# A change to a kernel

A Trainium2 kernel in raw Bass. Each change is traced through the code before it is run; then its result is given, and at the end why.

## The inputs

From the reference program:

~~~python
D_MODEL = 2048
BATCH = 1
SEQ = 256
DEPTH = 1
SSM_WIDTH = D_MODEL // 2
SSM_GROUP = 16
SSM_GROUPS = SSM_WIDTH // SSM_GROUP
SSM_STATE = 64
ATTN_WIDTH = D_MODEL - SSM_WIDTH
HEAD_DIM = 128
N_HEADS = ATTN_WIDTH // HEAD_DIM
DILATED_BRANCHES = ((128, 1), (512, 4), (2048, 16))
FFN_HIDDEN = ((8 * D_MODEL + 3 * 256 - 1) // (3 * 256)) * 256
IN_PROJ_WIDTH = SSM_WIDTH + 3 * ATTN_WIDTH
N_MOD = 6
DT_MIN = 1e-3
DT_MAX = 1e-1
NORM_EPS = 1e-6
MASK_VALUE = -1e30
DEPTH_2 = 2
GRID_W = 64
CTX_LEN = 256
ROPE_THETA = 10000.0
Q_BLOCK = 128
LN_EPS = 1e-6
RMS_EPS = 1e-6
A_HEADS = 8
A_Q_LORA = 768
A_KV_LORA = 512
A_NOPE = 128
A_ROPE = 64
A_V = 128
A_SCALE = (A_NOPE + A_ROPE) ** -0.5
B_HEADS = 8
B_KV_HEADS = 2
B_GROUP = B_HEADS // B_KV_HEADS
B_HEAD_DIM = 128
B_SCALE = B_HEAD_DIM ** -0.5
A_WIDTH = A_HEADS * A_V
B_WIDTH = B_HEADS * B_HEAD_DIM
ATTN_WIDTH_2 = A_WIDTH + B_WIDTH
C_EXPAND = 2
C_WIDTH = C_EXPAND * D_MODEL
C_GROUPS = 16
N_EVEN = (DEPTH_2 + 1) // 2
def setup_inputs(seed=0):
    out = dict(first_inputs(seed))
    for name, value in second_inputs(seed + 1).items():
        if name != "x":
            out[name + "_2"] = value
    return out
def setup_inputs(seed=0):
    import zlib
    import numpy as np
    out = dict(_drawn_inputs(seed))
    spreads = {}
    factors = {'norm1_w': 8.0,
     'ssm_a_re': 64.0,
     'ssm_a_im': 64.0,
     'ssm_log_dt': 64.0,
     'ssm_b_re': 64.0,
     'ssm_b_im': 64.0,
     'ssm_c_re': 64.0,
     'ssm_c_im': 64.0,
     'q_norm_w': 8.0,
     'k_norm_w': 8.0,
     'norm2_w': 8.0,
     'ctx_2': 8.0,
     'c_ctx_2': 5.682,
     'ada_b_2': 8.0,
     'ln_b_2': 4.135,
     'w_in_attn_2': 3.416,
     'wq_b_2': 8.0,
     'q_lora_norm_2': 8.0,
     'kv_lora_norm_2': 8.0,
     'wkv_b_2': 5.081,
     'q_norm_b_2': 24.734,
     'k_norm_b_2': 26.119,
     'w_out_attn_2': 3.517}
    for name, (base, spread) in spreads.items():
        noise = np.random.default_rng([zlib.crc32(name.encode()), seed]).standard_normal(out[name].shape)
        drawn = base * np.exp(spread * noise) if base else spread * noise
        out[name] = __import__('jax').numpy.asarray(drawn.astype(out[name].dtype))
    for name, factor in factors.items():
        out[name] = (out[name] * factor).astype(out[name].dtype)
    return out
~~~

## The kernel

This version passes the check below. Parts that the changes do not touch are left out, as marked.

~~~python
from contextlib import ExitStack
import numpy as np
import concourse.bass as bass
from concourse import mybir
P = 128
D = 2048
S = 256
TT = S // P
KT = D // P
CW = 512
F32 = mybir.dt.float32
F32R = mybir.dt.float32r
# ... lines 13 to 16 left out
GROUPS, STATE, GCH = 64, 64, 16
PAIRS = GROUPS // 2
# ... lines 19 to 27 left out
RING = 8
SPLITS = 4
UPC = KT // 2
U_IN = 0
# ... lines 32 to 39 left out
COLS = {}
# ... lines 41 to 43 left out
    COLS[_n] = slice(_o, _o + _w)
    _o += _w
NCOLS = _o
# ... lines 47 to 54 left out
    def wait(self):
        if self.i is None:
            self.eng.wait_ge(self.sem, self.n)
        else:
            self.eng.wait_ge(self.sem, self.i * self.per + (self.n - self.lo * self.per))
# ... lines 60 to 65 left out
def program(nc, dram, out):
# ... lines 67 to 70 left out
            sem_names[name] = ctx.enter_context(nc.semaphore(name))
        return sem_names[name]
# ... lines 73 to 81 stand in the diff
    condz = sb(ctx, "cond_windows", [P, 2, KT, 35])
    sel = sb(ctx, "select", [P, 2, 8])
    powers = sb(ctx, "powers", [P, 2, CW])
    a1 = ExitStack()
    pre = sb(a1, "ssm_preparation", [P, 16 * CW])
    a1.close()
    hh = sb(ctx, "hh", [P, KT, S], F32R)
# ... lines 89 to 91 left out
    ident = sb(ctx, "ident", [P, P])
    ones = sb(ctx, "ones", [P, P])
    cols = sb(ctx, "cols", [P, NCOLS])
    cond = sb(ctx, "cond", [P, 48])
    modc = sb(ctx, "modc", [P, 192])
    modx = sb(ctx, "modx", [P, 32])
    mscalex = sb(ctx, "mscalex", [P, KT])
    mscale = sb(ctx, "mscale", [P, KT])
# ... lines 100 to 104 left out
    psum = ctx.enter_context(nc.psum_tensor("psum", [P, 8, CW], F32))
    h32 = sb(ctx, "h32", [P, 2, 2, S])
# ... lines 107 to 109 left out
    neg = sb(ctx, "neg", [P, TT])
# ... lines 111 to 113 left out
    d4 = sb(ctx, "skip_columns", [P, PAIRS])
    m = ExitStack()
# ... lines 116 to 122 stand in the diff
    s_hi, s_lo, s_mm = sem("unit_high"), sem("unit_low"), sem("unit_used")
    s_acc, s_red, s_mod = sem("ada_ops"), sem("ada_reduced"), sem("mod_ready")
    s_slot = [sem(f"ada_slot_landed{j}") for j in range(8)]
    s_zc, s_aused, s_condz, s_sel = sem("cond_windows_zero"), sem("ada_round_used"), sem("cond_windows_ready"), sem("select_ready")
    s_arow, s_atr, s_mcol = sem("ada_row"), sem("ada_row_turned"), sem("ada_columns")
    arow = h32[:].rearrange("p a b c -> p (a b c)")[:, 0:CW]
# ... lines 129 to 149 stand in the diff
        for k in range(kn):
            for ah, al, t, bank in tiles:
                o = psum[:, bank, 0:w]
                a = slice(t * P, t * P + P)
                h, lw = whi[:, u % SPLITS, k, 0:w], wlo[:, u % SPLITS, k, 0:w]
                nc.tensor.matmul(o, ah[:, kt + k, a], h, start=(kt + k == first_kt), stop=False)
                nc.tensor.matmul(o, ah[:, kt + k, a], lw, start=False, stop=False)
                ins = nc.tensor.matmul(o, al[:, kt + k, a], h, start=False, stop=(kt + k == last_kt))
# ... lines 158 to 166 stand in the diff
        ph = (m >= 64) + (m >= 160)
# ... lines 168 to 174 stand in the diff
            t = ffn_slots[:, b]
        return t, s_slot[b], 16 * ((0, 8, 20)[ph] + k // n + 1), (m - n) // 2 + 1 if k >= n else 0
    def slots_sp(sp, m0, m1):
        for m in range(m0, m1):
            pair, kt = PE_PAIRS[m // 16], m % 16
            w, c = (dram["w_ada"][0], pair) if pair < 12 else (dram["ada_w_2"][0], pair - 12)
            t, landed, _, used = slot(m)
            if used:
                sp.wait_ge(s_aused, used)
            sp.dma_start(t, w[kt * P:(kt + 1) * P, c * 1024:(c + 1) * 1024]).then_inc(landed, 16)
    def rounds_pe(pe, r0, r1):
        for r in range(r0, r1):
            n = r // 8
            st = next(k for k, (p0, np_, v) in enumerate(PE_SETS) if p0 <= n < p0 + np_)
            p0, np_, vectors = PE_SETS[st]
            if r == 8 * p0:
                if st == 0:
                    pe.wait_ge(s_condz, 4)
                elif SET_BANKS[st][0] == SET_BANKS[st - 1][1]:
                    pe.wait_ge(s_mcol, st)
                else:
                    pe.wait_ge(s_arow, st)
            pi = n - p0
            for e in range(2):
                _, landed, count, _ = slot(2 * r + e)
                pe.wait_ge(landed, count)
            for half in range(2):
                for e in range(2):
                    kt, g = (2 * r + e) % 16, 2 * half + e
                    ins = nc.tensor.matmul(psum[32 * g:32 * g + 32, SET_BANKS[st][0]],
                                           condz[:, vectors - 1, kt, 3 - pi:35 - pi],
                                           slot(2 * r + e)[0][:, half * CW:(half + 1) * CW], start=(pi == 0 and kt < 2),
                                           stop=(pi == np_ - 1 and kt >= 14), tile_position=(0, 32 * g))
            ins.then_inc(s_aused, 1)
    def set_rounds(st):
        return 8 * (PE_SETS[st][0] + PE_SETS[st][1])
    def set_row_act(act, st):
        act.wait_ge(s_aused, set_rounds(st))
        if st:
            act.wait_ge(s_atr, st)
        nc.scalar.copy(arow, psum[:, SET_BANKS[st][0]]).then_inc(s_arow, 1)
    def set_turn_pe(pe, st):
        pe.wait_ge(s_arow, st + 1)
        pe.wait_ge(s_sel, 1)
        if st:
            pe.wait_ge(s_mcol, st)
        np_, vectors = PE_SETS[st][1:]
        n = 4 * (vectors - 1) + np_
        o = psum[:, 7, 0:8 * n].rearrange("p (r c) -> p c r", c=8)
        for half in range(2):
            for j in range(4):
                ins = nc.tensor.matmul(o[:, 4 * half + j], arow[:, j * P:(j + 1) * P], sel[:, half, 0:n],
                                       start=True, stop=True)
        ins.then_inc(s_atr, 1)
# ... lines 229 to 234 stand in the diff
            nc.vector.tensor_tensor(modx[:], psum[:, 7, n:2 * n], bias, ALU.add)
        nc.vector.tensor_tensor(modc[:, c0:c0 + n], psum[:, 7, 0:n], bias, ALU.add).then_inc(s_mcol, 1)
# ... lines 237 to 246 left out
    def ada_load(sp, q, jj):
        src, c = ada_src(q)
# ... lines 249 to 255 stand in the diff
    acc = powers
    def ada_sum(dve, q, jj):
# ... lines 258 to 260 left out
        for kt in range(4 * jj, 4 * jj + 4):
            if kt % 2 == 0:
                dve.wait_ge(s_slot[4 + kt // 2 % 4], 16 * (20 + 2 * g + kt // 8 + 1))
            c0 = 0 if q < 24 else 16
# ... lines 265 to 281 left out
    def ada_store(dve, q):
        dve.wait_ge(s_red, dve_rank(q) + 2)
        bias = cols[:, COLS["bada"].start + 4 * q:COLS["bada"].start + 4 * q + 8]
        nc.vector.tensor_tensor(modc[:, 4 * q:4 * q + 8], psum[:, 6, 0:8], bias, ALU.add).then_inc(s_mod, 2)
    s_st, s_rs, s_xn = sem("norm_stats"), sem("norm_rstd"), sem("normed")
    s_tp, s_h32, s_hh, s_hl = sem("turned"), sem("turned32"), sem("turned_high"), sem("turned_low")
# ... lines 288 to 292 left out
    def norm_rest_dve(dve, ch, k, src, xn, rms):
# ... lines 294 to 306 left out
        for t in range(TT):
            if rms:
                ins = nc.vector.tensor_scalar(xn[:, t], src[:, t], rstd[:, t], None, ALU.mult)
            else:
                ins = nc.vector.tensor_scalar(xn[:, t], src[:, t], mv[:, t, 0:1], rstd[:, t], ALU.subtract, ALU.mult)
            ins.then_inc(s_xn, 1)
# ... lines 313 to 318 stand in the diff
            if 8 * k + r >= 2:
# ... lines 320 to 326 stand in the diff
    def turn_dve(dve, k, h32, scale, shift, r0=0, r1=8, banks=(4, 5)):
        for r in range(r0, r1):
            n = 8 * k + r
            dve.wait_ge(s_tp, n + 1)
# ... lines 331 to 348 stand in the diff
        for r in range(r0, r1):
# ... lines 350 to 364 left out
    def gate_act(act, k, row, bank=6, r0=0, r1=4):
        for r in range(r0, r1):
            act.wait_ge(s_grow, 4 * k + r + 1)
            nc.scalar.copy(row[:, r * CW:(r + 1) * CW], psum[:, bank]).then_inc(s_growc, 1)
    rawf = raw[:].rearrange("p a b c -> p (a b c)")
    arawf = araw[:].rearrange("p a b c -> p (a b c)")
    xn = xacc
    diag = h32[:].rearrange("p a b c -> p a (b c)")
# ... lines 373 to 381 stand in the diff
    kt4f = kt4[:].rearrange("p g n -> p (g n)")
# ... lines 383 to 385 left out
    ct = [v.rearrange("p (r g d c) -> p r g d c", r=2, g=16, d=4) for v in (xf, arawf)]
# ... lines 387 to 396 left out
    s_b, s_cpad, s_dist = sem("b_landed"), sem("c_landed"), sem("masks_landed")
    s_fun, s_arg = sem("ssm_functions"), sem("ssm_arguments")
    s_W, s_wt, s_bt4 = sem("W_ready"), sem("W_turned"), sem("bt4_ready")
    s_ktp, s_kt4, s_ktz, s_ct, s_d4 = sem("kt4_summed"), sem("kt4_ready"), sem("kt4_zero"), sem("ct_ready"), sem("skip_ready")
# ... lines 401 to 408 left out
    s_sg, s_gt, s_gy, s_gh, s_gl = (sem("glu_" + n) for n in ("sigmoid", "turned", "y", "high", "low"))
    s_chd, s_chp = sem("dve_chain"), sem("pool_chain")
    s_cneg = sem("c_negated")
# ... lines 412 to 418 left out
    def ssm_params_dve(dve, ch):
        V = nc.vector
        def tt(o, a, b, op):
            ch(V.tensor_tensor(o, a, b, op))
            ch.wait()
# ... lines 424 to 437 left out
        ch(V.scalar_tensor_tensor(out=r2, in0=r, scalar=-1.0, in1=r, op0=ALU.mult, op1=ALU.max))
# ... lines 439 to 441 left out
        ar, ai = apow[:, 0, :, 0], apow[:, 1, :, 0]
# ... lines 443 to 453 left out
        tt(t0, ai, are, ALU.mult)
        tt(t1, nr, aim, ALU.mult)
        tt(zi, t0, t1, ALU.subtract)
# ... lines 457 to 469 stand in the diff
            ta, tb = (pre[:, 3072 + 512 * q:3072 + 512 * q + PAIRS * n].rearrange("p (g j) -> p g j", g=PAIRS)
                      for q in range(2))
            tt(ta, pr, br, ALU.mult)
# ... lines 473 to 484 left out
        for e, j in enumerate((0, 7)):
# ... lines 486 to 522 stand in the diff
        act.wait_ge(s_arg, 1)
# ... lines 524 to 527 left out
    def bt4(pair, ri):
        n = 2 * (pair % 16) + ri
        if pair < 16:
            return proj[:, n // 16, 1024 + P * (n % 16):1024 + P * (n % 16) + P]
        if n < 16:
            return proj[:, n // 8, 3072 + P * (n % 8):3072 + P * (n % 8) + P]
        return bt_x[:, n - 16]
    def bt4_group(g):
        n = 4 * (g % 8)
        if g < 8:
            return proj[:, n // 16, 1024 + P * (n % 16):1024 + P * (n % 16) + CW]
        if n < 16:
# ... lines 540 to 563 stand in the diff
        act.wait_ge(s_ktp, b + 1)
        act.wait_ge(s_ktz, 1)
        for j in range(4):
            for i in range(j + 1):
                k = 32 * (3 - j + i)
                ins = nc.scalar.copy(kt4[32 * i:32 * i + 32, 16 * b:16 * b + 16, 32 * j:32 * j + 32],
                                     psum[k:k + 32, 4 + b].rearrange("p (g c) -> p g c", g=16))
        ins.then_inc(s_kt4, 1)
# ... lines 572 to 578 left out
    def u_turn_pe(pe, b):
# ... lines 580 to 582 left out
        else:
            pe.wait_ge(s_kt4, 2)
# ... lines 585 to 590 left out
    def u4_part(copy, b, pp):
        for i in range(4):
            src = psum[32 * pp:32 * pp + 32, 4:6].rearrange("p b (f m i) -> p b f m i", f=2, i=4)[:, :, :, :, i]
            ins = copy(u4(b)[32 * i:32 * i + 32, :, pp::4], src)
        return ins
    def u4_act(act, b):
        act.wait_ge(s_ut, b + 1)
        u4_part(nc.scalar.copy, b, 0)
        u4_part(nc.scalar.copy, b, 1).then_inc(s_u4a, 1)
# ... lines 600 to 603 left out
    def ends_pe(pe, b):
        pe.wait_ge(s_u4a, b + 1)
        pe.wait_ge(s_u4v, b + 1)
        if b == 0:
            pe.wait_ge(s_bt4, 16)
# ... lines 609 to 613 left out
    def ends_act(act, b):
        act.wait_ge(s_L, b + 1)
        for ri in range(2):
            nc.scalar.copy(hs[:, b, ri].rearrange("p (a g) m -> p a (g m)", a=2), psum[:, 4 + 2 * ri:6 + 2 * ri]).then_inc(s_H, 1)
    def scan(pool, ch, b):
        h = hs[:, b]
        hv = h.rearrange("p r g (c j) -> p r g c j", j=8)
# ... lines 621 to 626 stand in the diff
            ch(isa.tensor_tensor(o, a, b, op))
            ch.wait()
        def advance(e, prev, nxt, t0, t1, wide):
            ar = pw4[:, 0:1, g, 7 * e:7 * e + 1].rearrange("p r g j -> p r (g j)").broadcast_to([P, 2, 16])
            ai = aim2[:, e, :, g]
            if wide:
                ar, ai = ar.unsqueeze(3).broadcast_to([P, 2, 16, 8]), ai.unsqueeze(3).broadcast_to([P, 2, 16, 8])
# ... lines 634 to 654 left out
    def y_pe(pe, b):
        pe.wait_ge(s_H, 4)
        pe.wait_ge(s_ct, b + 1)
# ... lines 658 to 747 left out
    def a1_max_dve(dve, ch, h, i=None):
# ... lines 749 to 752 left out
        ch(nc.vector.scalar_tensor_tensor(out=prob.rearrange("p t s -> p (t s)"), in0=dist.rearrange("p t s -> p (t s)"),
                                          scalar=sl, in1=psum[:, 3], op0=ALU.mult, op1=ALU.add))
# ... lines 755 to 763 left out
    def a1_prob_dve(dve, ch, h, i=None):
# ... lines 765 to 776 left out
        for kt in range(2):
# ... lines 778 to 861 left out
    def pairs_sp(sp, u0, w, steps, i0=0, c0=0, peel=False):
# ... lines 863 to 899 left out
    def pairs_pe(pe, u0, steps, s_ev, b0=0, beside=None):
# ... lines 901 to 909 left out
        if beside:
            step(1)
# ... lines 912 to 931 stand in the diff
        multiply(pe, U_IN + n, lat(IN_BANK[o]), 2 * j, KT - 1)
    def glu_load(sp, n):
# ... lines 934 to 940 stand in the diff
                sp.dma_start(dist, dram["dist"].rearrange("(t p) s -> p t s", p=P)).then_inc(s_dist, 16)
                sp.dma_start(count, dram["count"].rearrange("(t p) s -> p t s", p=P)).then_inc(s_dist, 16)
        for n in range(8):
            glu_load(sp, n)
# ... lines 945 to 956 stand in the diff
            if n == 40:
# ... lines 958 to 1008 left out
        rounds_pe(pe, 47, 48)
# ... lines 1010 to 1026 stand in the diff
                act.wait_ge(s_y, 1)
                a1_square_act(act, 0, 0)
# ... lines 1029 to 1086 left out
        high(act, U_GLU + 6)
        high(act, U_GLU + 7)
# ... lines 1089 to 1099 stand in the diff
            if n == 42:
                a1_mean_dve(dve, 0)
            low(dve, U_IN + n)
# ... lines 1103 to 1136 left out
        low(dve, U_GLU + 6)
        low(dve, U_GLU + 7)
# ... lines 1139 to 1145 stand in the diff
            if n == 3:
                sp.wait_ge(s_pr, 8)
                sp.dma_start(x[:], dram["x"][0].rearrange("(t p) n -> p t n", p=P)).then_inc(s_x, 16)
            if n < 28:
                slots_sp(sp, 104 + 2 * n, 106 + 2 * n)
    def out_pe(pe):
        for n in range(4 * UPC):
# ... lines 1153 to 1160 left out
            if n in (3, 4, 6, 7):
# ... lines 1162 to 1168 stand in the diff
    def out_act(act):
        for n in range(4 * UPC):
            if n in (6, 7, 9, 10):
# ... lines 1172 to 1178 stand in the diff
        dve.wait_ge(s_growc, 4 if u0 == U_OUT else 12)
        dve.wait_ge(s_mm, at(u0 + UPC * (c + 1), UPC * per, i))
# ... lines 1181 to 1218 left out
    def hidden_sp(sp, H, c, q=None, perq=0, lo=0):
        n = 24 if not isinstance(c, int) or c > 0 else 16
        before = (c - 1) * CW if isinstance(c, int) else sp.snap((c - 1) * CW)
        for j in range(n):
            if j < 16:
                w, col = ((H.wg, H.gcol), (H.wu, H.ucol))[j // 8]
                src = w_rows(w, 2 * (j % 8), 2)[:, :, bass.ds(before + (CW + col), CW)]
# ... lines 1226 to 1239 left out
    def hidden_end_sp(sp, H):
        c = H.steps
        for jj in range(8):
            src = w_rows(H.wd, 4 * (c - 1) + 2 * (jj % 2), 2)[:, :, (jj // 2) * CW:(jj // 2 + 1) * CW]
            load(sp, H.u0 + 24 * c - 8 + jj, src)
    def hidden_turn_act(act, H, c, r):
        act.wait_ge(H.t, c * 2 + (r - 1))
        if r == 0:
            act.wait_ge(s_mm, H.used(c, -1))
        nc.scalar.copy(hidh[:, 2 * r:2 * r + 2], psum[:, 6].rearrange("p (a b) -> p a b", a=2)).then_inc(H.h, 1)
    def hidden_turn_dve(dve, H, c, r):
        dve.wait_ge(H.h, c * 2 + (r - 1))
        if r == 0:
            dve.wait_ge(s_mm, H.used(c, -1))
        nc.vector.tensor_tensor(hidl[:, 2 * r:2 * r + 2], psum[:, 6].rearrange("p (a b) -> p a b", a=2),
                                hidh[:, 2 * r:2 * r + 2].bitcast(F32), ALU.subtract).then_inc(H.l, 1)
    def hidden_silu_act(act, H, c):
        act.wait_ge(s_mm, H.used(c, 7))
# ... lines 1258 to 1260 left out
    def hidden_store_act(act, H, c, g):
# ... lines 1262 to 1264 left out
        nc.scalar.copy(dfts[:, 2 * g:2 * g + 2], psum[:, 2:4]).then_inc(H.v, 1)
    TURN_AT = {False: ((1, 6), (9, 14)), True: ((9, 13), (12, 16))}
    def hidden_act(act, H, c):
        first = isinstance(c, int) and c == 0
        for j in range(16 if first else 24):
# ... lines 1270 to 1275 left out
            if j == 11:
# ... lines 1277 to 1283 stand in the diff
            if not H.fourier and c == 10 and j in range(6, 21, 2):
                turn_act(act, 2, h32, ch_h, j // 2 - 3, j // 2 - 2)
# ... lines 1286 to 1298 left out
    def hidden_up_dve(dve, H, c):
        dve.wait_ge(s_mm, H.used(c, 15))
# ... lines 1301 to 1316 left out
    def hidden_add_dve(dve, H, c, n):
        dve.wait_ge(s_mm, H.used(c, 17 + 2 * n))
        o = xacc[:, :, n * CW:(n + 1) * CW]
        nc.vector.tensor_tensor(o, o, psum[:, BANK[n]:BANK[n] + 2], ALU.add).then_inc(H.dv, 1)
    def hidden_dve(dve, H, c, q=None, perq=0, lo=0):
        first, second = (isinstance(c, int) and c == v for v in (0, 1))
        n = 16 if first else 24
        for j in range(n):
            if not first:
# ... lines 1326 to 1334 left out
                if j == 19:
# ... lines 1336 to 1342 stand in the diff
                        gate_dve(dve, 1, 80, diag, 2 + (j - 15) // 2, 3 + (j - 15) // 2)
# ... lines 1344 to 1362 left out
    def hidden_end_dve(dve, H):
# ... lines 1364 to 1370 left out
        for jj in range(8):
            low(dve, H.u0 + 24 * c - 8 + jj)
            if jj in (4, 6):
                dve.wait_ge(s_mm, H.u0 + 24 * c - 8 + jj - 2)
                hidden_tail_add(dve, H, (jj - 4) // 2)
        for n in (2, 3):
            dve.wait_ge(s_mm, H.u0 + 24 * c - 8 + 2 * n + 2)
# ... lines 1378 to 1403 left out
        for half in range(2):
# ... lines 1405 to 1430 left out
        multiply(pe, tiles=[(hidh, hidl, t, BANK[n] + t) for t in range(TT)], kt=2 * (jj % 2), last_kt=3, **unit)
    def hidden_pe(pe, H, c, q=None, perq=0, lo=0):
        first = isinstance(c, int) and c == 0
        later = not isinstance(c, int) or c >= 2
        for j in range(16 if first else 24):
# ... lines 1436 to 1453 left out
            if not H.fourier and 1 <= c <= 8 and j % 6 == 5:
                r = 80 + 4 * (c - 1) + j // 6
# ... lines 1456 to 1462 stand in the diff
            if not H.fourier and c == 10 and j in range(2, 17, 2):
# ... lines 1464 to 1668 left out
        V = nc.vector
# ... lines 1670 to 1705 left out
        V = nc.vector
# ... lines 1707 to 1720 left out
        V = nc.vector
# ... lines 1722 to 1730 left out
    def rope(ch, v, heads, n, table, tmp, done=None):
        V = nc.vector
# ... lines 1733 to 1741 left out
        ins = V.tensor_tensor(v, v, t, ALU.add)
# ... lines 1743 to 1837 left out
        kn, w = pair_unit(s)
        if s < 6:
            src = w_rows(dram["wq_b_2"][0], s, 1)[:, :, 384 * i:384 * i + 384]
        elif s in (8, 9):
# ... lines 1842 to 1847 left out
        kn, w = pair_unit(s)
# ... lines 1849 to 1851 left out
        kn, w = pair_unit(s)
# ... lines 1853 to 1855 left out
        kn, w = pair_unit(s)
# ... lines 1857 to 1864 left out
        elif s in (8, 9):
# ... lines 1866 to 1923 left out
        for kt in range(4):
# ... lines 1925 to 1980 left out
        ins = nc.scalar.copy(qT2[:, 0], psum[:, 0, 0:S])
# ... lines 1982 to 2230 left out
        pairs_dve(dve, U_AOUT, 2, ch=ch, ch_per=2,
                  evac=lambda e, c, per, i: gated(e, ch, c, per, i, U_AOUT, x, x, ALPHA, s_aev, row3, tmp3))
# ... lines 2233 to 2245 left out
    def rest_pe(pe):
# ... lines 2247 to 2252 left out
        pe.wait_ge(s_hl, 40)
# ... lines 2254 to 2257 left out
    def _(sp):
# ... lines 2259 to 2270 stand in the diff
        ffn_steps(sp, lambda c, q, per, lo: hidden_sp(sp, ffn, c, q, per, lo))
# ... lines 2272 to 2275 left out
        ch = Chain(pool, s_chp)
# ... lines 2277 to 2294 left out
    def _(act):
        act.wait_ge(s_const, 16)
        nc.scalar.activation(cond[:], cols[:, 0:48], ACT.Silu).then_inc(s_sil, 1)
        act.wait_ge(s_zc, 1)
        for v, c in enumerate(("c", "c2")):
            nc.scalar.activation(condz[:, v, :, 3], cols[:, COLS[c]], ACT.Silu).then_inc(s_condz, 1)
# ... lines 2301 to 2315 stand in the diff
        out_act(act)
        turn_act(act, 1, h32, hh)
# ... lines 2318 to 2321 left out
    def _(dve):
        ch = Chain(dve, s_chd)
# ... lines 2324 to 2327 left out
        for half in range(2):
            rows = slice(64 * half, 64 * half + 64)
            ins = nc.vector.tensor_tensor(sel[rows, half], ident[rows, 64 * half:64 * half + 8],
                                          ident[rows, 64 * half + 32:64 * half + 40], ALU.add)
        ins.then_inc(s_sel, 1)
# ... lines 2333 to 2358 stand in the diff
        ch.wait()
        turn_dve(dve, 1, h32, mscale, modc[:, 48:64])
        ffn_steps(dve, lambda c, q, per, lo: hidden_dve(dve, ffn, c, q, per, lo))
        rest_dve(dve, ch)
    @block.tensor
# ... lines 2364 to 2381 stand in the diff
        turn_pe(pe, 1, xn, 1)
        pe.wait_ge(s_hl, 16)
# ... lines 2384 to 2443 left out
    dram = {k: nc.dram_tensor("in_" + k, v.shape, F32, kind="ExternalInput").ap() for k, v in arrays.items()}
# ... lines 2445 to 2448 left out
~~~

## The check

Each version is built for the chip and then run in the instruction-level simulator with its race detector on. The run must end, and the outputs must be finite and agree with the reference within bounds. A version can fail by a data race, a semaphore race, a deadlock, NaN or inf, wrong values, a read of memory that it has not written, or a refusal by the build. The simulator fills memory that was never written with NaN and refuses most reads of bytes that still belong to an earlier tile.

## Change 1, to the kernel above

~~~diff
--- before.py
+++ after.py
@@ -73,9 +73,6 @@
     def sb(stack, name, shape, dt=F32):
         return stack.enter_context(nc.sbuf_tensor(name, shape, dt))
     raw = sb(ctx, "raw", [P, RING, 2, CW])
-    a1 = ExitStack()
-    start_slots = sb(a1, "start_slots", [P, 8, 2 * CW])
-    a1.close()
     whi = sb(ctx, "whi", [P, SPLITS, 2, CW], F32R)
     wlo = sb(ctx, "wlo", [P, SPLITS, 2, CW], F32R)
     araw = sb(ctx, "araw", [P, 4, 2, CW])
@@ -116,7 +113,7 @@
     proj = sb(m, "proj", [P, TT, 4096])
     kt4 = sb(m, "kt4", [P, PAIRS, P])
     bt_x = sb(m, "bt_x", [P, 16, P])
-    ptmp = sb(m, "pool_scan_tmp", [P, 900])
+    ptmp = sb(m, "pool_scan_tmp", [P, 1024])
     m.close()
     row1 = proj[:, 1, 1024:3072]
     s_raw = [sem(f"raw_landed{j}") for j in range(RING)]
@@ -129,21 +126,27 @@
     block = ctx.enter_context(nc.Block())
     def w_rows(w, kt, kn):
         return w.rearrange("(k p) n -> p k n", p=P)[:, kt:kt + kn]
+    def landing(u):
+        return araw[:, u % 4] if u < RING else raw[:, u % RING]
     def load(sp, u, src, w=CW, per=0, i=None):
         kn = src.shape[1]
         if i is not None or u >= RING:
             sp.wait_ge(s_lo, at(u - RING + 1, per, i))
-        sp.dma_start(raw[:, u % RING, 0:kn, 0:w], src).then_inc(s_raw[u % RING], 16)
+        elif u >= 4:
+            sp.wait_ge(s_lo, u - 3)
+        if RING <= u < 2 * RING:
+            sp.wait_ge(s_aused, 29 + (u - RING) // 2)
+        sp.dma_start(landing(u)[:, 0:kn, 0:w], src).then_inc(s_raw[u % RING], 16)
     def high(act, u, w=CW, kn=2, per=0, i=None):
         act.wait_ge(s_raw[u % RING], 16 * (u // RING + 1) + (16 if u >= U_AIN + UPC else 0))
         if i is not None or u >= SPLITS:
             act.wait_ge(s_mm, at(u - SPLITS + 1, per, i))
-        nc.scalar.copy(whi[:, u % SPLITS, 0:kn, 0:w], raw[:, u % RING, 0:kn, 0:w]).then_inc(s_hi, 1)
+        nc.scalar.copy(whi[:, u % SPLITS, 0:kn, 0:w], landing(u)[:, 0:kn, 0:w]).then_inc(s_hi, 1)
     def low(dve, u, w=CW, kn=2, per=0, i=None):
         dve.wait_ge(s_hi, at(u + 1, per, i))
         if i is not None or u >= SPLITS:
             dve.wait_ge(s_mm, at(u - SPLITS + 1, per, i))
-        nc.vector.tensor_tensor(wlo[:, u % SPLITS, 0:kn, 0:w], raw[:, u % RING, 0:kn, 0:w],
+        nc.vector.tensor_tensor(wlo[:, u % SPLITS, 0:kn, 0:w], landing(u)[:, 0:kn, 0:w],
                                 whi[:, u % SPLITS, 0:kn, 0:w].bitcast(F32), ALU.subtract).then_inc(s_lo, 1)
     def multiply(pe, u, tiles, kt, last_kt, w=CW, kn=2, per=0, i=None, first_kt=0):
         pe.wait_ge(s_lo, at(u + 1, per, i))
@@ -158,9 +161,9 @@
         ins.then_inc(s_mm, 1)
     def lat(b0):
         return [(hh, hl, t, b0 + t) for t in range(TT)]
-    PE_PAIRS = (0, 1, 2, 3, 4, 5, 6, 7, 8, 9, 12, 13, 14, 15)
-    PE_SETS = ((0, 4, 1), (4, 2, 1), (6, 4, 1), (10, 4, 2))
-    SET_BANKS = ((6, 7), (6, 7), (6, 7), (7, 7))
+    PE_PAIRS = (1, 3, 0, 2, 4, 5, 6, 7, 8, 9, 12, 13, 14, 15)
+    PE_SETS = ((0, 2, 1), (2, 2, 1), (4, 2, 1), (6, 4, 1), (10, 4, 2))
+    SET_BANKS = ((6, 7), (6, 7), (6, 7), (6, 7), (7, 7))
     PHASES = ((0, 8), (64, 8), (160, 4))
     ADA_ROUNDS = 8 * len(PE_PAIRS)
     def slot(m):
@@ -168,7 +171,7 @@
         k, n = m - PHASES[ph][0], PHASES[ph][1]
         b = k % n
         if ph == 0:
-            t = start_slots[:, b]
+            t = raw[:, b].rearrange("p a b -> p (a b)")
         elif ph == 1:
             t = arawf[:, 1024 * b:1024 * b + 1024] if b < 4 else kt4f[:, 1024 * (b - 4):1024 * (b - 3)]
         else:
@@ -229,6 +232,14 @@
     def set_store_dve(dve, st):
         p0, np_, vectors = PE_SETS[st]
         c0, n = 8 * PE_PAIRS[p0], 8 * np_
+        if st < 2:
+            dve.wait_ge(s_atr, st + 1)
+            for r in range(2):
+                k = slice(c0 + 16 * r, c0 + 16 * r + 8)
+                bias = cols[:, COLS["bada"].start + c0 + 16 * r:COLS["bada"].start + c0 + 16 * r + 8]
+                ins = nc.vector.tensor_tensor(modc[:, k], psum[:, 7, 8 * r:8 * r + 8], bias, ALU.add)
+            ins.then_inc(s_mcol, 1)
+            return
         bias = cols[:, COLS["bada"].start + c0:COLS["bada"].start + c0 + n]
         dve.wait_ge(s_atr, st + 1)
         if vectors == 2:
@@ -249,7 +260,7 @@
         g = dve_rank(q)
         for n in (2 * jj, 2 * jj + 1):
             if g == 0 and n < 4:
-                sp.wait_ge(s_aused, set_rounds(2))
+                sp.wait_ge(s_aused, set_rounds(3))
             else:
                 sp.wait_ge(s_acc, 16 * g + 2 * (n - 3))
             sp.dma_start(araw[:, n % 4], src[:, 2 * n:2 * n + 2, c:c + CW]).then_inc(s_slot[4 + n % 4], 16)
@@ -313,6 +324,8 @@
     def norm_pool(pool, k):
         pool.wait_ge(s_st, k + 1)
         nc.gpsimd.tensor_tensor(rstd[:], ms[:], mhalf[:, 0:2].unsqueeze(2), ALU.pow).then_inc(s_rs, 1)
+    def turned(k, r):
+        return (r + 4) % 8 if k == 0 else r
     def turn_pe(pe, k, xn, kn, r0=0, r1=8, banks=(4, 5)):
         pe.wait_ge(s_xn, 2 * kn + 2)
         for r in range(r0, r1):
@@ -320,7 +333,7 @@
                 pe.wait_ge(s_h32, 8 * k + r - (banks[0] != banks[1]))
             for j in range(2):
                 for t in range(TT):
-                    kt = 2 * r + j
+                    kt = 2 * turned(k, r) + j
                     ins = nc.tensor.transpose(psum[:, banks[r % 2], j * S + t * P:j * S + t * P + P],
                                               xn[:, t, kt * P:(kt + 1) * P], ident[:])
             ins.then_inc(s_tp, 1)
@@ -331,18 +344,20 @@
             if n >= 2:
                 dve.wait_ge(s_hl, n - 1)
             for j in range(2):
-                kt = 2 * r + j
+                kt = 2 * turned(k, r) + j
                 ins = nc.vector.tensor_scalar(h32[:, r % 2, j], psum[:, banks[r % 2], j * S:(j + 1) * S],
                                               scale[:, kt:kt + 1], shift[:, kt:kt + 1], ALU.mult, ALU.add)
             ins.then_inc(s_h32, 1)
     def turn_act(act, k, h32, oh, r0=0, r1=8):
         for r in range(r0, r1):
             act.wait_ge(s_h32, 8 * k + r + 1)
-            nc.scalar.copy(oh[:, 2 * r:2 * r + 2], h32[:, r % 2]).then_inc(s_hh, 1)
+            kt = 2 * turned(k, r)
+            nc.scalar.copy(oh[:, kt:kt + 2], h32[:, r % 2]).then_inc(s_hh, 1)
     def turn_pool(pool, k, h32, oh, ol):
         for r in range(8):
             pool.wait_ge(s_hh, 8 * k + r + 1)
-            nc.gpsimd.tensor_tensor(ol[:, 2 * r:2 * r + 2], h32[:, r % 2], oh[:, 2 * r:2 * r + 2].bitcast(F32),
+            kt = 2 * turned(k, r)
+            nc.gpsimd.tensor_tensor(ol[:, kt:kt + 2], h32[:, r % 2], oh[:, kt:kt + 2].bitcast(F32),
                                     ALU.subtract).then_inc(s_hl, 1)
     s_diag, s_grow, s_growc = sem("gate_diag"), sem("gate_spread"), sem("gate_row")
     def gate_dve(dve, k, col0, diag, r0=0, r1=4):
@@ -373,9 +388,16 @@
     small = [pre[:, 32 * n:32 * n + 32] for n in range(24)]
     bpad = pre[:, 1024:3072].rearrange("p (r g c) -> p r g c", r=2, g=PAIRS)
     btmp = pre[:, 3072:4096].rearrange("p (g c) -> p g c", g=PAIRS)
-    cpad = pre[:, 4096:6144].rearrange("p (r g c) -> p r g c", r=2, g=PAIRS)
-    ctmp = pre[:, 6144:8192].rearrange("p (g d c) -> p g d c", g=16, d=4)
-    W = rawf.rearrange("p (r g i c) -> p r g i c", r=2, g=PAIRS, i=4)
+    wtmp = pre[:, 1024:2048].rearrange("p (g c) -> p g c", g=PAIRS)
+    cpad = proj[:, :, 0:1024].rearrange("p r (g c) -> p r g c", g=PAIRS)
+    ctmp = ptmp[:].rearrange("p (g d c) -> p g d c", g=8, d=4)
+    W = (proj[:, :, 1024:3072].rearrange("p t (g r i c) -> p t g r i c", g=8, r=2, i=4),
+         proj[:, :, 3072:4096].rearrange("p t (g r i c) -> p t g r i c", g=4, r=2, i=4),
+         bt_x[:].rearrange("p (t g r) (i c) -> p t g r i c", t=1, r=2, i=4))
+    def of_pairs(v, n):
+        t, g = ((2, 8), (2, 4), (1, 8))[n]
+        g0 = (0, 16, 24)[n]
+        return v[:, g0:g0 + t * g].rearrange("p (t g) c -> p t g c", t=t)
     powf = powers[:].rearrange("p a b -> p (a b)")
     apow = powf[:, 0:256].rearrange("p (r g j) -> p r g j", r=2, g=PAIRS)
     pw4 = powf[:, 256:768].rearrange("p (r g j) -> p r g j", r=2, g=PAIRS)
@@ -457,13 +479,13 @@
         tt(zi, zi, dn, ALU.mult)
         zrb, zib = (z.unsqueeze(2).broadcast_to([P, PAIRS, 2 * GCH]) for z in (zr, zi))
         dve.wait_ge(s_b, 16)
-        bbar = W[:, :, :, 3]
-        tt(bbar[:, 0], zrb, bpad[:, 0], ALU.mult)
-        tt(btmp, zib, bpad[:, 1], ALU.mult)
-        tt(bbar[:, 0], bbar[:, 0], btmp, ALU.subtract)
-        tt(bbar[:, 1], zrb, bpad[:, 1], ALU.mult)
-        tt(btmp, zib, bpad[:, 0], ALU.mult)
-        tt(bbar[:, 1], bbar[:, 1], btmp, ALU.add)
+        for r, (u, v, op) in enumerate(((0, 1, ALU.subtract), (1, 0, ALU.add))):
+            for n in range(3):
+                ch(V.tensor_tensor(W[n][:, :, :, r, 3], of_pairs(zrb, n), of_pairs(bpad[:, u], n), ALU.mult))
+            tt(btmp, zib, bpad[:, v], ALU.mult)
+            for n in range(3):
+                ch(V.tensor_tensor(W[n][:, :, :, r, 3], W[n][:, :, :, r, 3], of_pairs(btmp, n), op))
+            ch.wait()
         def double(pw, n):
             br, bi = (pw[:, q, :, n - 1:n].broadcast_to([P, PAIRS, n]) for q in range(2))
             pr, pi = pw[:, 0, :, 0:n], pw[:, 1, :, 0:n]
@@ -486,37 +508,46 @@
             ch(V.tensor_scalar(aim2[:, e, 1], pw4[:, 1, :, j], -1.0, None, ALU.mult))
             ch(V.tensor_copy(aim2[:, e, 0], pw4[:, 1, :, j]))
         ch.wait()
-    def windows_dve(dve, ch):
+    def windows_dve(dve, ch, i):
         V = nc.vector
-        br, bi = W[:, 0, :, 3], W[:, 1, :, 3]
-        for i in range(3):
-            ar, ai = (apow[:, q, :, 2 - i:3 - i].broadcast_to([P, PAIRS, 2 * GCH]) for q in range(2))
-            for q, (u, v, op) in enumerate(((br, bi, ALU.subtract), (bi, br, ALU.add))):
-                ch(V.tensor_tensor(W[:, q, :, i], ar, u, ALU.mult))
-                ch(V.tensor_tensor(btmp, ai, v, ALU.mult))
-                ch.wait()
-                ins = V.tensor_tensor(W[:, q, :, i], W[:, q, :, i], btmp, op)
+        ar, ai = (apow[:, q, :, 2 - i:3 - i].broadcast_to([P, PAIRS, 2 * GCH]) for q in range(2))
+        for q, op in enumerate((ALU.subtract, ALU.add)):
+            for n in range(3):
+                ch(V.tensor_tensor(W[n][:, :, :, q, i], of_pairs(ar, n), W[n][:, :, :, q, 3], ALU.mult))
+                ch(V.tensor_tensor(of_pairs(wtmp, n), of_pairs(ai, n), W[n][:, :, :, 1 - q, 3], ALU.mult))
+            ch.wait()
+            for n in range(3):
+                ins = V.tensor_tensor(W[n][:, :, :, q, i], W[n][:, :, :, q, i], of_pairs(wtmp, n), op)
                 ch(ins)
-                ch.wait()
-        V.tensor_copy(neg[:, 0:1], W[:, 0, 0, 0, 0:1]).then_inc(s_W, 1)
-    def reads_dve(dve, ch):
+            ch.wait()
+        if i == 2:
+            V.tensor_copy(neg[:, 0:1], neg[:, 1:2]).then_inc(s_W, 1)
+    def reads_dve(dve, ch, b, half):
         V = nc.vector
-        dve.wait_ge(s_cneg, 1)
-        dve.wait_ge(s_xn, 2)
-        for b in range(2):
-            g = slice(16 * b, 16 * b + 16)
-            ar, ai = (apow[:, q, g].unsqueeze(3).broadcast_to([P, 16, 4, 2 * GCH]) for q in range(2))
-            cr, cn = (cpad[:, q, g].unsqueeze(2).broadcast_to([P, 16, 4, 2 * GCH]) for q in range(2))
-            ch(V.tensor_tensor(ct[b][:, 0], ai, cn, ALU.mult))
-            ch(V.tensor_tensor(ctmp, ar, cr, ALU.mult))
+        if b == half == 0:
+            dve.wait_ge(s_cneg, 1)
+            dve.wait_ge(s_xn, 2)
+        if b and not half:
+            dve.wait_ge(s_lo, RING)
+        g = slice(16 * b + 8 * half, 16 * b + 8 * half + 8)
+        ar, ai = (apow[:, q, g].unsqueeze(3).broadcast_to([P, 8, 4, 2 * GCH]) for q in range(2))
+        cr, cn = (cpad[:, q, g].unsqueeze(2).broadcast_to([P, 8, 4, 2 * GCH]) for q in range(2))
+        o = ct[b][:, :, 8 * half:8 * half + 8]
+        ch(V.tensor_tensor(o[:, 0], ai, cn, ALU.mult))
+        ch(V.tensor_tensor(ctmp, ar, cr, ALU.mult))
+        ch.wait()
+        ch(V.tensor_tensor(o[:, 0], o[:, 0], ctmp, ALU.add))
+        ch(V.tensor_tensor(o[:, 1], ar, cn, ALU.mult))
+        ch.wait()
+        ch(V.tensor_tensor(ctmp, ai, cr, ALU.mult))
+        ch.wait()
+        ins = V.tensor_tensor(o[:, 1], o[:, 1], ctmp, ALU.subtract)
+        if half:
+            ins.then_inc(s_ct, 1)
+            dve.wait_ge(s_ct, b + 1)
+        else:
+            ch(ins)
             ch.wait()
-            ch(V.tensor_tensor(ct[b][:, 0], ct[b][:, 0], ctmp, ALU.add))
-            ch(V.tensor_tensor(ct[b][:, 1], ar, cn, ALU.mult))
-            ch.wait()
-            ch(V.tensor_tensor(ctmp, ai, cr, ALU.mult))
-            ch.wait()
-            V.tensor_tensor(ct[b][:, 1], ct[b][:, 1], ctmp, ALU.subtract).then_inc(s_ct, 1)
-            dve.wait_ge(s_ct, b + 1)
     def ssm_params_act(act):
         act.wait_ge(s_const, 16)
         nc.scalar.activation(small[0], cols[:, COLS["ldt"]], ACT.Exp).then_inc(s_fun, 1)
@@ -540,24 +571,25 @@
             return proj[:, n // 8, 3072 + P * (n % 8):3072 + P * (n % 8) + CW]
         return bt_x[:, n - 16:n - 12].rearrange("p g n -> p (g n)")
     def window_turn_pe(pe, g0, g1):
-        pe.wait_ge(s_W, 1)
         for g in range(g0, g1):
-            if g >= 4:
-                pe.wait_ge(s_bt4, g - 3)
+            if g < 2:
+                pe.wait_ge(s_kt4, g + 1)
+            else:
+                pe.wait_ge(s_bt4, g - 1)
             for j in range(4):
-                ins = nc.tensor.transpose(psum[:, g % 4, j * P:(j + 1) * P], W[:, j % 2, 2 * g + j // 2]
-                                          .rearrange("p i c -> p (i c)"), ident[:])
+                ins = nc.tensor.transpose(psum[:, 4 + g % 2, j * P:(j + 1) * P], bt4(2 * g + j // 2, j % 2), ident[:])
             ins.then_inc(s_wt, 1)
     def window_turn_act(act):
         for g in range(16):
             act.wait_ge(s_wt, g + 1)
-            nc.scalar.copy(bt4_group(g), psum[:, g % 4]).then_inc(s_bt4, 1)
+            nc.scalar.copy(bt4_group(g), psum[:, 4 + g % 2]).then_inc(s_bt4, 1)
     def kt4_pe(pe, b):
         pe.wait_ge(s_W, 1)
         pe.wait_ge(s_cneg, 1)
+        pe.wait_ge(s_h32, 4)
         for g in range(16):
             for ri in range(2):
-                ins = nc.tensor.matmul(psum[:, 4 + b, 32 * g:32 * g + 32], W[:, ri, 16 * b + g].rearrange("p i c -> p (i c)"),
+                ins = nc.tensor.matmul(psum[:, 4 + b, 32 * g:32 * g + 32], bt4(16 * b + g, ri),
                                        cpad[:, ri, 16 * b + g], start=(ri == 0), stop=(ri == 1))
         ins.then_inc(s_ktp, 1)
     def kt4_act(act, b):
@@ -621,6 +653,7 @@
         g = slice(16 * b, 16 * b + 16)
         isa = nc.gpsimd
         pool.wait_ge(s_H, 2 * b + 2)
+        pool.wait_ge(s_ct, 2)
         if b:
             pool.wait_ge(s_scan, 1)
         def tt(o, a, b, op):
@@ -912,20 +945,32 @@
             step(2, beside=beside)
         for i in range(3 if beside else 1, steps):
             step(i)
+    IN_FIRST = ((0, 4), (1, 4), (0, 5), (1, 5), (0, 6), (1, 6), (0, 7), (1, 7),
+                (0, 0), (1, 0), (0, 1), (0, 2), (0, 3), (1, 1), (1, 2), (1, 3))
+    def in_unit(n):
+        return IN_FIRST[n] if n < 16 else (n // UPC, n % UPC)
     IN_ORDER = (0, 1, 2, 4, 6, 3, 5, 7)
     IN_BANK = (0, 2, 0, 2, 0, 6, 4, 6)
     def in_evac(act, o):
         c = IN_ORDER[o]
-        act.wait_ge(s_mm, U_IN + UPC * (o + 1))
+        act.wait_ge(s_mm, U_IN + (UPC * (o + 1) if o else 13))
+        if o < 2:
+            act.wait_ge(s_ct, 2)
+            act.wait_ge(s_ktp, 2)
         if o in (2, 4):
             act.wait_ge(s_L, o // 2)
         nc.scalar.copy(proj[:, :, c * CW:(c + 1) * CW], psum[:, IN_BANK[o]:IN_BANK[o] + 2]).then_inc(s_inev, 1)
     def in_load(sp, n):
-        c = IN_ORDER[n // UPC]
-        load(sp, U_IN + n, w_rows(dram["w_in"][0], 2 * (n % UPC), 2)[:, :, c * CW:(c + 1) * CW])
+        o, j = in_unit(n)
+        c = IN_ORDER[o]
+        load(sp, U_IN + n, w_rows(dram["w_in"][0], 2 * j, 2)[:, :, c * CW:(c + 1) * CW])
     def in_mult(pe, n):
-        o, j = n // UPC, n % UPC
-        if j == 0 and o >= 2:
+        o, j = in_unit(n)
+        if o < 2:
+            pe.wait_ge(s_hl, (j + 4) % 8 + 1)
+            multiply(pe, U_IN + n, lat(IN_BANK[o]), 2 * j, 7, first_kt=8)
+            return
+        if j == 0:
             pe.wait_ge(s_inev, o - 1)
             if o == 6:
                 pe.wait_ge(s_yv, 1)
@@ -934,7 +979,7 @@
         c, j = n // 4, n % 4
         load(sp, U_GLU + n, w_rows(dram["ssm_w_glu"][0], 2 * j, 2)[:, :, c * CW:(c + 1) * CW])
     def in_sp(sp):
-        for n in range(8 * UPC):
+        for n in range(8, 8 * UPC):
             in_load(sp, n)
             if n == 48:
                 sp.wait_ge(s_y, 1)
@@ -945,12 +990,12 @@
         sp.wait_ge(s_y, 2)
         slots_sp(sp, 64, 104)
     def in_pe(pe):
-        for n in range(43):
+        for n in range(10, 43):
             in_mult(pe, n)
             for b in range(2):
-                if n == 12 + 8 * b:
+                if n == 16 + 6 * b:
                     u_turn_pe(pe, b)
-                if n == 16 + 8 * b:
+                if n == 19 + 6 * b:
                     ends_pe(pe, b)
             if n == 38:
                 y_pe(pe, 0)
@@ -1010,17 +1055,19 @@
         glu_turn_pe(pe, 0)
         rounds_pe(pe, 48, 52)
         a1_pv_pe(pe, 7)
-        set_turn_pe(pe, 1)
+        set_turn_pe(pe, 2)
         glu_turn_pe(pe, 1)
         a1_out_pe(pe)
     def in_act(act):
-        for n in range(42):
-            if n >= UPC and n % UPC == 3:
+        for n in range(12, 42):
+            if n == 15:
+                in_evac(act, 0)
+            if n >= 2 * UPC and n % UPC == 3:
                 in_evac(act, n // UPC - 1)
             for b in range(2):
-                if n == 16 + 8 * b:
+                if n == 19 + 6 * b:
                     u4_act(act, b)
-                if n == 20 + 8 * b:
+                if n == 23 + 6 * b:
                     ends_act(act, b)
             high(act, U_IN + n)
             if n == 39:
@@ -1089,11 +1136,19 @@
         a1_exp_act(act, 7)
         glu_sigmoid_act(act, 1)
         a1_pT_act(act, 7)
-        set_row_act(act, 1)
+        set_row_act(act, 2)
+    def first_columns_dve(dve, ch, st):
+        set_store_dve(dve, st)
+        dve.wait_ge(s_mcol, st + 1)
+        k = slice(8 - 8 * st, 16 - 8 * st)
+        ch(nc.vector.scalar_tensor_tensor(out=mscale[:, k], in0=modc[:, 16 + k.start:16 + k.stop], scalar=1.0,
+                                          in1=cols[:, COLS["n1"].start + k.start:COLS["n1"].start + k.stop],
+                                          op0=ALU.add, op1=ALU.mult))
+        ch.wait()
     def in_dve(dve, ch):
-        for n in range(44):
+        for n in range(12, 44):
             for b in range(2):
-                if n == 15 + 8 * b:
+                if n == 18 + 6 * b:
                     u4_dve(dve, b)
             if n == 41:
                 y_dve(dve, 0)
@@ -1139,7 +1194,7 @@
         a1_y_dve(dve, 6)
         a1_prob_dve(dve, ch, 7)
         a1_y_dve(dve, 7)
-        set_store_dve(dve, 1)
+        set_store_dve(dve, 2)
     def out_sp(sp):
         for n in range(4 * UPC):
             load(sp, U_OUT + n, w_rows(dram["w_out"][0], 2 * (n % UPC), 2)[:, :, (n // UPC) * CW:(n // UPC + 1) * CW])
@@ -1162,7 +1217,7 @@
                 r = (3, 4, 6, 7).index(n)
                 gate_pe(pe, 0, diag, 7, r, r + 1)
             if n == 30:
-                set_turn_pe(pe, 2)
+                set_turn_pe(pe, 3)
             multiply(pe, U_OUT + n, lat(2 * (c % 2)), 2 * j, KT - 1)
             if n < 28:
                 rounds_pe(pe, 52 + n, 53 + n)
@@ -1172,7 +1227,7 @@
                 r = (6, 7, 9, 10).index(n)
                 gate_act(act, 0, row1, 7, r, r + 1)
             high(act, U_OUT + n)
-        set_row_act(act, 2)
+        set_row_act(act, 3)
     s_oev = sem("mixed_added")
     mixed_tmp = xaf[:, 0:2 * CW].rearrange("p (t n) -> p t n", t=TT)
     def gated(dve, ch, c, per, i, u0, dst, src, scale, s_ev, row, mixed_tmp, b0=0):
@@ -1277,7 +1332,7 @@
                 hidden_silu_act(act, H, c)
             if not H.fourier and c == 9:
                 if j == 2:
-                    set_row_act(act, 3)
+                    set_row_act(act, 4)
                 if j in (14, 16, 20, 22):
                     r = (14, 16, 20, 22).index(j)
                     gate_act(act, 1, row2, 7, r, r + 1)
@@ -1336,7 +1391,7 @@
                     hidden_up_dve(dve, H, c)
                 if not H.fourier and c == 9:
                     if j == 8:
-                        set_store_dve(dve, 3)
+                        set_store_dve(dve, 4)
                     if j == 10:
                         gate_dve(dve, 1, 80, diag, 0, 2)
                     if j in (15, 17):
@@ -1456,7 +1511,7 @@
                 rounds_pe(pe, r, r + 1)
             if not H.fourier and c == 9:
                 if j == 4:
-                    set_turn_pe(pe, 3)
+                    set_turn_pe(pe, 4)
                 if j in (11, 13, 17, 19):
                     r = (11, 13, 17, 19).index(j)
                     gate_pe(pe, 1, diag, 7, r, r + 1)
@@ -2259,12 +2314,15 @@
         sp.dma_start(cols[:], dram["cols"]).then_inc(s_const, 16)
         sp.dma_start(ident[:], dram["ident"]).then_inc(s_one, 16)
         sp.dma_start(pre[:, 1024:3072].rearrange("p (r n) -> p r n", r=2), dram["b_pad"].rearrange("r p n -> p r n")).then_inc(s_b, 16)
-        slots_sp(sp, 0, 4)
+        slots_sp(sp, 0, 2)
         sp.dma_start(x[:], dram["x"][0].rearrange("(t p) n -> p t n", p=P)).then_inc(s_x, 16)
-        sp.dma_start(pre[:, 4096:6144].rearrange("p (r n) -> p r n", r=2), dram["c_pad"].rearrange("r p n -> p r n")).then_inc(s_cpad, 16)
-        slots_sp(sp, 4, 64)
-        sp.wait_ge(s_wt, 16)
-        sp.wait_ge(s_ktp, 2)
+        slots_sp(sp, 2, 32)
+        sp.dma_start(proj[:, :, 0:1024], dram["c_pad"].rearrange("r p n -> p r n")).then_inc(s_cpad, 16)
+        for k in range(8):
+            in_load(sp, k)
+            if k >= 1:
+                slots_sp(sp, 32 + 4 * (k - 1), 36 + 4 * (k - 1))
+        slots_sp(sp, 60, 64)
         in_sp(sp)
         out_sp(sp)
         sp.wait_ge(s_oev, 4)
@@ -2301,15 +2359,27 @@
         nc.scalar.activation(condz[:, 1, :, 7], cols[:, COLS["cctx"]], ACT.Silu).then_inc(s_condz, 2)
         skip_act(act)
         ssm_params_act(act)
+        set_row_act(act, 0)
+        for r in range(4):
+            turn_act(act, 0, h32, hh, r, r + 1)
+            if r % 2:
+                high(act, U_IN + r // 2)
         act.wait_ge(s_cpad, 16)
         nc.scalar.mul(cpad[:, 1], cpad[:, 1], -1.0).then_inc(s_cneg, 1)
+        high(act, U_IN + 2)
+        high(act, U_IN + 3)
+        kt4_act(act, 0)
+        high(act, U_IN + 4)
+        high(act, U_IN + 5)
+        kt4_act(act, 1)
+        high(act, U_IN + 6)
+        high(act, U_IN + 7)
         window_turn_act(act)
-        kt4_act(act, 0)
-        kt4_act(act, 1)
-        set_row_act(act, 0)
-        act.wait_ge(s_ct, 2)
-        act.wait_ge(s_ktp, 2)
-        turn_act(act, 0, h32, hh)
+        act.wait_ge(s_hl, 4)
+        set_row_act(act, 1)
+        for r in range(4, 8):
+            turn_act(act, 0, h32, hh, r, r + 1)
+            high(act, U_IN + 4 + r)
         in_act(act)
         glu_act(act)
         a1_out_act(act)
@@ -2333,26 +2403,41 @@
         ssm_params_dve(dve, ch)
         dve.wait_ge(s_x, 16)
         nc.vector.tensor_scalar(qcol[:], cols[:, COLS["qn"]], HD ** -0.5, None, ALU.mult).then_inc(s_qc, 1)
-        windows_dve(dve, ch)
         norm_dve(dve, ch, 0, x, xn, True)
-        reads_dve(dve, ch)
-        set_store_dve(dve, 0)
-        dve.wait_ge(s_mcol, 1)
-        ch(nc.vector.scalar_tensor_tensor(out=mscale[:], in0=modc[:, 16:32], scalar=1.0, in1=cols[:, COLS["n1"]],
-                                          op0=ALU.add, op1=ALU.mult))
-        ch.wait()
-        turn_dve(dve, 0, h32, mscale, modc[:, 0:16])
+        windows_dve(dve, ch, 0)
+        windows_dve(dve, ch, 1)
+        first_columns_dve(dve, ch, 0)
+        for r in range(4):
+            turn_dve(dve, 0, h32, mscale, modc[:, 0:16], r, r + 1)
+            if r % 2:
+                low(dve, U_IN + r // 2)
+        windows_dve(dve, ch, 2)
+        low(dve, U_IN + 2)
+        low(dve, U_IN + 3)
+        reads_dve(dve, ch, 0, 0)
+        low(dve, U_IN + 4)
+        low(dve, U_IN + 5)
+        reads_dve(dve, ch, 0, 1)
+        low(dve, U_IN + 6)
+        low(dve, U_IN + 7)
+        first_columns_dve(dve, ch, 1)
+        for r in range(4, 8):
+            turn_dve(dve, 0, h32, mscale, modc[:, 0:16], r, r + 1)
+            low(dve, U_IN + 4 + r)
+            if r == 5:
+                reads_dve(dve, ch, 1, 0)
+        reads_dve(dve, ch, 1, 1)
         in_dve(dve, ch)
         glu_dve(dve)
         a1_out_dve(dve)
-        dve.wait_ge(s_mcol, 2)
+        dve.wait_ge(s_mcol, 3)
         gate_dve(dve, 0, 32, diag, 0, 2)
         dve.wait_ge(s_x, 32)
         pairs_dve(dve, U_OUT, 2, ch=ch, ch_per=2,
                   evac=lambda e, c, per, i: gated(e, ch, c, per, i, U_OUT, x, x, 1.0, s_oev, row1, mixed_tmp))
         dve.wait_ge(s_oev, 4)
-        set_store_dve(dve, 2)
-        dve.wait_ge(s_mcol, 3)
+        set_store_dve(dve, 3)
+        dve.wait_ge(s_mcol, 4)
         norm_dve(dve, ch, 1, x, xn, True)
         ch(nc.vector.scalar_tensor_tensor(out=mscale[:], in0=modc[:, 64:80], scalar=1.0, in1=cols[:, COLS["n2"]],
                                           op0=ALU.add, op1=ALU.mult))
@@ -2364,18 +2449,34 @@
     def _(pe):
         pe.wait_ge(s_one, 16)
         pe.wait_ge(s_sil, 1)
-        rounds_pe(pe, 0, 16)
-        for k in range(4):
-            window_turn_pe(pe, 4 * k, 4 * k + 4)
+        rounds_pe(pe, 0, 14)
+        turn_pe(pe, 0, xn, 0, 0, 2)
+        rounds_pe(pe, 14, 16)
+        set_turn_pe(pe, 0)
+        turn_pe(pe, 0, xn, 0, 2, 4)
+        for k in range(2):
             rounds_pe(pe, 16 + 2 * k, 18 + 2 * k)
+            in_mult(pe, 2 * k)
+            in_mult(pe, 2 * k + 1)
         kt4_pe(pe, 0)
-        rounds_pe(pe, 24, 27)
+        rounds_pe(pe, 20, 21)
+        in_mult(pe, 4)
         kt4_pe(pe, 1)
-        rounds_pe(pe, 27, 32)
-        set_turn_pe(pe, 0)
-        pe.wait_ge(s_kt4, 2)
-        turn_pe(pe, 0, xn, 0)
-        pe.wait_ge(s_hl, 8)
+        in_mult(pe, 5)
+        rounds_pe(pe, 21, 23)
+        in_mult(pe, 6)
+        in_mult(pe, 7)
+        for k in range(8):
+            window_turn_pe(pe, 2 * k, 2 * k + 2)
+            rounds_pe(pe, 23 + k, 24 + k)
+        rounds_pe(pe, 31, 32)
+        pe.wait_ge(s_bt4, 16)
+        turn_pe(pe, 0, xn, 0, 4, 6)
+        set_turn_pe(pe, 1)
+        turn_pe(pe, 0, xn, 0, 6, 7)
+        in_mult(pe, 8)
+        turn_pe(pe, 0, xn, 0, 7, 8)
+        in_mult(pe, 9)
         pe.wait_ge(s_ones, 1)
         in_pe(pe)
         out_pe(pe)
~~~

### Trace

1. The diff, hunk by hunk.
 - `start_slots` is removed; `ptmp` grows from 900 to 1024 floats.
 - `landing(u)` puts units 0–7 in `araw[:, u % 4]`. `load` gains waits on `s_lo` (u 4–7) and `s_aused` (u 8–15); `high` and `low` read `landing`.
 - `PE_PAIRS`, `PE_SETS`, `SET_BANKS`: set 0 is split into two sets; phase 0 slots move to `raw`.
 - `set_store_dve` gets a branch for st < 2; set numbers move up by one elsewhere.
 - `turned` rotates the transpose order for k = 0, in PE, DVE, ACT and Pool.
 - `cpad`, `ctmp`, `wtmp` and `W` move into `proj`, `ptmp`, `pre` and `bt_x`; `windows_dve` and `reads_dve` are cut into parts.
 - `window_turn_pe/act` use banks 4 and 5; `kt4_pe` reads `bt4`; `scan` waits for `s_ct`.
 - `IN_FIRST` interleaves units 0–15; the evacuation and turn positions in `in_pe`, `in_act` and `in_dve` move.
 - The opening sequences of SP, ACT, DVE and PE are rewritten.

2. Split sets. Set 0 holds pairs 1 and 3, set 1 holds pairs 0 and 2. `c0 = 8 * PE_PAIRS[p0]` gives 8 and 0. The slices are 8:16 and 24:32, then 0:8 and 16:24, read from `psum[:, 7, 8 * r:8 * r + 8]`. `mscale` slice `8 - 8 * st` gives 8:16, then 0:8, with `modc` offset 16. These agree.

3. Accumulation of units 0–15. For o = 0 the units are n = 0, 2, 4, 6, 8, 10, 11, 12 with j = 4, 5, 6, 7, 0, 1, 2, 3. Start is at kt 8 (`first_kt=8`), stop at kt 7 on n = 12. `in_evac` waits for 13 on `s_mm`. For o = 1 the last is n = 15, count 16. Both hold.

4. Does the new `W` match `bt4`? Pair 9, ri 1: n = 19, so `proj[:, 1, 1024 + 384]`. In `W[0]`, t = 1, g = 1, r = 1 gives 256 + 128 = 384. Pair 24, ri 0: n − 16 = 0, and `W[2]` starts at `bt_x[:, 0]`. The same bytes are named.

5. `wtmp` against `hh`. `pre` and `hh` share their start. The first four turns write `hh[:, 8:16]`, floats 2048 to 4095. `windows_dve(…, 2)` afterwards uses `pre[:, 1024:2048]`. The ranges are disjoint; `hh[:, 0:8]` is written only after `s_h32` 5, which follows that call on DVE and its `ch.wait()`.

6. `arow` shares `h32[:, 0]`. `act.wait_ge(s_hl, 4)` precedes `set_row_act(act, 1)`, and DVE turn 4 follows the wait on `s_atr` 2. Ordered.

7. Raw reuse. The last slot in buffer b is m = 56 + b, round 28 + b//2, count 29 + b//2. The wait `29 + (u - RING) // 2` gives exactly that for u = 8 + b.

8. Progress of SP in the opening. The loop is `in_load(sp, k)`, then for k ≥ 1 `slots_sp(sp, 32 + 4 * (k - 1), 36 + 4 * (k - 1))`. The wait per slot is `(m - n) // 2 + 1` on `s_aused`, with n = 8:
 - k = 1: m 32–35, counts 13, 13, 14, 14.
 - k = 3: m 40–43, counts 17, 17, 18, 18.
 - k = 4: m 44–47, counts 19, 19, 20, 20, after `s_lo` 1.
 - k = 5: m 48–51, counts 21, 21, 22, 22, after `s_lo` 2.
 - k = 6: m 52–55, counts 23, 23, 24, 24, after `s_lo` 3.
 - k = 7: unit 7 after `s_lo` 4, then m 56–59.

9. Progress of PE. After `rounds_pe(pe, 0, 16)` in pieces: rounds 16, 17, units 0, 1; rounds 18, 19, units 2, 3; `kt4_pe(0)`; round 20; unit 4; `kt4_pe(1)`; unit 5; `rounds_pe(pe, 21, 23)`, which is rounds 21 and 22; units 6 and 7; only then `window_turn_pe` and `rounds_pe(pe, 23 + k, 24 + k)`. Each round adds one to `s_aused`, so before units 6 and 7 the value is 23.

10. Can the early part of this be walked? Round 20 uses m 40, 41, loaded at k = 3. Unit 4 is loaded at k = 4 once `low` 0 is done. Slots 44–47 need 20, met by rounds up to 19. Slots 48 and 49 need 21, met by round 20; unit 5 was loaded before them. Slots 50 and 51 need 22, met by round 21, which uses m 42, 43 and follows unit 5. Round 22 uses m 44, 45. Unit 6 is loaded after slot 51. No cycle up to here.

11. Can SP reach unit 7? After unit 6, SP issues m = 52 and 53 on count 23. At m = 54 it stands on `sp.wait_ge(s_aused, 24)`. The 24th increment comes from round 23, the last reader of slot 6 (m = 46). On PE round 23 stands behind `in_mult(pe, 7)`.

12. What does `in_mult(pe, 7)` need? `multiply` waits `s_lo` ≥ 8. `low(dve, U_IN + 7)` waits `s_hi` ≥ 8; `high(act, U_IN + 7)` waits `s_raw[7]` ≥ 16. The only source of that increment is the load of unit 7, issued by SP at k = 7, behind the m = 54 wait. The loop closes: SP waits for PE round 23, PE for DVE, DVE for ACT, ACT for SP.

13. Could anything break the cycle? `s_aused` is incremented only by `ins.then_inc(s_aused, 1)` in `rounds_pe`, once per round. SP issues its stream in order, and the Trainium skill's hang page names an unsatisfiable set of semaphore waits as a hang cause. Its DMA page places semaphore waits on the issuing sequencer, so a later load cannot overtake the blocked one. No timing avoids it.

14. The remaining places. Window turns wait `s_kt4` for g < 2 and `s_bt4` g − 1 after, so banks 4 and 5 are guarded. `reads_dve` for b = 1 waits `s_lo` 8 before writing `araw`. `in_evac` for o < 2 waits for `s_ct` 2 and `s_ktp` 2 before covering `cpad`. The aliases in the left-out lines 387–396 cannot be judged.

15. Weighing. The wait cycle at slot 54 is met on every schedule, before any output. The earlier steps yield no race or refusal ahead of it. The forecast is a hang in the opening phase, with SP at `s_aused` 24 and PE at `s_lo` 8.

Verdict before the run: it deadlocks (chance of passing: 3 in 100).

### Result

The version read memory that it had not written, or went out of bounds.

~~~text
RuntimeError: Attempt to read data for sbuf tensor neg (id: 35) accessed memory that's uninitialized
~~~

## Trying a fix

The message names tensor `neg`; its id 35 marks no line. `windows_dve` with i = 2 ends in `V.tensor_copy(neg[:, 0:1], neg[:, 1:2])`, placed before any printed write of `neg`. The change replaced the old source, an element of `W`. The repair needs a written source: `W[0][:, 0, 0, 0, 0, 0:1]` is written at i = 0 and complete through `ch.wait()`, and ACT overwrites it only after `s_W` reached PE.

Behind it stands the cycle of steps 10 to 13. SP holds unit 7 behind slot 54, which needs `s_aused` 24. PE runs round 23 only after unit 7. Round 23 reads slots 46 and 47, issued at k = 4, so it can run before units 6 and 7. Rounds 24 to 31 then follow the eight window-turn groups, and the separate round 31 goes.

~~~diff
--- before.py
+++ after.py
@@ -522,5 +522,5 @@
             ch.wait()
         if i == 2:
-            V.tensor_copy(neg[:, 0:1], neg[:, 1:2]).then_inc(s_W, 1)
+            V.tensor_copy(neg[:, 0:1], W[0][:, 0, 0, 0, 0, 0:1]).then_inc(s_W, 1)
     def reads_dve(dve, ch, b, half):
         V = nc.vector
@@ -2464,11 +2464,10 @@
         kt4_pe(pe, 1)
         in_mult(pe, 5)
-        rounds_pe(pe, 21, 23)
+        rounds_pe(pe, 21, 24)
         in_mult(pe, 6)
         in_mult(pe, 7)
         for k in range(8):
             window_turn_pe(pe, 2 * k, 2 * k + 2)
-            rounds_pe(pe, 23 + k, 24 + k)
-        rounds_pe(pe, 31, 32)
+            rounds_pe(pe, 24 + k, 25 + k)
         pe.wait_ge(s_bt4, 16)
         turn_pe(pe, 0, xn, 0, 4, 6)
~~~

The copy now reads finished bytes. Count 24 arrives before unit 6 is multiplied, so SP passes slots 54 and 55 and loads unit 7; slots 56 to 63 need 25 to 28, met by rounds 24 to 27 without a later unit. All 32 rounds still run once and in order. The risk is a race or stale wait in left-out lines of Pool, the scan or the turn of u, which the early stop hid. Chance of passing: 77 in 100.

The patched version passed the check.

The run confirms that the two hunks together pass, though it was not made on a chip. Neither hunk was tested alone, and no run showed the hang, which rests on the count. The patch removes both faults. The first hunk only restores a source that the check accepts, and the copy still writes the same column of `neg` and raises `s_W`; the second removes a wait cycle that a chip would meet too. It moves round 23 ahead of units 6 and 7, so that round no longer stands among the window turns. Issuing unit 7 before slot 54 on SP would be another place to mend.

## Why change 1 failed

Before the change the copy read `W[:, 0, 0, 0, 0:1]`, bytes just computed; that protected the passing kernel. The deciding rule comes from the check: the simulator refuses a copy's read of SBUF memory that was never written. The copy seems only to carry the increment of `s_W`, since `ch.wait()` already stands before it. On a chip it would likely move harmless stale bytes (not run).

The second fault has its own rule. An engine that issues in order must not put a wait ahead of a load when the awaited increment itself depends on that load. By the code this cycle would also hang a chip (not run). Before the change, the slots lay in `start_slots`, and all of phase 0 was issued before the first unit, so no round of phase 0 waited for a unit.

The trace in hindsight. No step visited the changed copy. Step 1 reduced the hunk to "`windows_dve` and `reads_dve` are cut into parts" and left out `neg`, and step 4 checked only the layout of `W`. The new source was thus taken as written without asking by whom. The old copy wrote column 0 of `neg` only, and the new operand reads column 1. No printed line writes that column earlier; that no left-out line does so rests on the message.

Step 15 is false where it says that nothing is met ahead of the cycle. The copy follows `low` 1 on DVE, whereas the cycle leaves `low` 7 waiting, so the read is met first on every schedule. Steps 8 to 13 recount correctly. By that count the hang is a second fault, hidden by the earlier stop; the patched version does not have it.

To carry over. When an instruction gets a new source operand, even one whose value does not matter, find who writes exactly those bytes and what orders that write before the read. Then place every such read ahead of or behind any hang already found.
